# A change to a kernel

A Trainium2 kernel in raw Bass. Each change is traced through the code before it is run; then its result is given, and at the end why.

## The inputs

From the reference program:

~~~python
D_MODEL = 1024
BATCH = 1
SEQ = 256
DEPTH = 2
N_HEADS = 8
N_KV_HEADS = 2
HEAD_DIM = 64
ATTN_WIDTH = N_HEADS * HEAD_DIM
KV_WIDTH = N_KV_HEADS * HEAD_DIM
WINDOW = 128
ROT_DIM = HEAD_DIM // 4
ROPE_THETA = 500000.0
HGRN_HEADS = 4
HGRN_HEAD_DIM = 128
HGRN_WIDTH = HGRN_HEADS * HGRN_HEAD_DIM
CHUNK = 64
NORM_EPS = 1e-6
MASK_VALUE = -1e30
SPLITS = (ATTN_WIDTH, KV_WIDTH, KV_WIDTH, ATTN_WIDTH,
          HGRN_WIDTH, HGRN_WIDTH, HGRN_WIDTH, HGRN_WIDTH,
          D_MODEL, D_MODEL)
IN_WIDTH = 2 * ATTN_WIDTH + 2 * KV_WIDTH + 4 * HGRN_WIDTH + 2 * D_MODEL
DEPTH_2 = 1
N_ATT_HEADS = 8
ATT_WIDTH = N_ATT_HEADS * HEAD_DIM
Q_BLOCK = 128
CONV_WIDTH = 512
CONV_K = 3
N_GROUPS = 4
EXPERTS_PER_GROUP = 4
N_EXPERTS = N_GROUPS * EXPERTS_PER_GROUP
TOP_K_IN_GROUP = 2
D_EXPERT = 256
PLE_DIM = 256
EPS = 1e-6
NEG_INF = -1e30
PROJ_SIZES = (ATT_WIDTH, ATT_WIDTH, ATT_WIDTH, N_ATT_HEADS,
              CONV_WIDTH, CONV_WIDTH, CONV_WIDTH, D_MODEL, D_MODEL)
def setup_inputs(seed=0):
    out = dict(first_inputs(seed))
    for name, value in second_inputs(seed + 1).items():
        if name != "x":
            out[name + "_2"] = value
    return out
def setup_inputs(seed=0):
    import zlib
    import numpy as np
    out = dict(_drawn_inputs(seed))
    spreads = {}
    factors = {'attn_sinks': 8.0,
     'lb_logits': 6.515,
     'q_norm_g_2': 3.968,
     'k_norm_g_2': 4.785,
     'b_rg_2': 3.176,
     'b_re_2': 21.435,
     'ple_norm_g_2': 6.364}
    for name, (base, spread) in spreads.items():
        noise = np.random.default_rng([zlib.crc32(name.encode()), seed]).standard_normal(out[name].shape)
        drawn = base * np.exp(spread * noise) if base else spread * noise
        out[name] = __import__('jax').numpy.asarray(drawn.astype(out[name].dtype))
    for name, factor in factors.items():
        out[name] = (out[name] * factor).astype(out[name].dtype)
    return out
~~~

## The kernel

This version passes the check below. Parts that the changes do not touch are left out, as marked.

~~~python
from contextlib import ExitStack
import numpy as np
import concourse.bass as bass
from concourse import mybir
F32 = mybir.dt.float32
F32R = mybir.dt.float32r
I32 = mybir.dt.int32
U8 = mybir.dt.uint8
ALU = mybir.AluOpType
ACT = mybir.ActivationFunctionType
AX = mybir.AxisListType.X
P = 128
TT = 2
D = 1024
HEAD = 64
KT = D // P
W = 512
RING = 3
# ... lines 19 to 43 left out
TM = T2 + NT2
EXPERTS = 16
STEPS = 16
# ... lines 47 to 53 left out
EXPERT_TILES = step_tiles()
AT_TILE = {key: TM + 1 + i for i, key in enumerate(EXPERT_TILES)}
TG = TM + 1 + len(EXPERT_TILES)
# ... lines 57 to 92 left out
def last_tiles(names, tiles, first):
    at, out = first, {}
# ... lines 95 to 106 left out
COL_COUNT = dict(norm_w=2 * KT, attn_norm=KT, final_norm=KT, lb=2 * 4, hgrn=2, ffn_norm=KT,
                 ple_norm=KT, conv=3 * 4, q_gain=1, k_gain=1)
# ... lines 109 to 114 left out
def build(nc, A, out):
    ctx = ExitStack()
    with ctx:
# ... lines 118 to 126 left out
        hT_hi = sb("hT_hi", [P, KT, TT * P], F32R)
        hT_lo = sb("hT_lo", [P, KT, TT * P], F32R)
# ... lines 129 to 153 left out
        ident = sb("ident", [P, P])
# ... lines 155 to 201 left out
        y_hi = [None, late("y1_hi", [P, D], F32R, at=pair_at)]
        y_lo = [None, late("y1_lo", [P, D], F32R, at=pair_at + 4 * D)]
        pick = late("pick", [P, TT, 256], F32R)
        pick_T = late("pick_T", [P, 2, 256], F32R)
# ... lines 206 to 210 left out
        y_hi[0] = late("y0_hi", [P, D], F32R)
        y_lo[0] = late("y0_lo", [P, D], F32R)
# ... lines 213 to 229 left out
        def unit_psum(bank, u):
            n = 4 if u == 0 else 2
            return bank[:, 0:n * P].rearrange("p (c t) -> p c t", c=n)
# ... lines 233 to 267 left out
        by_size, minus_at, order, before = part(582, 4), part(586, 4), part(590, 4), part(594, 4)
        at_group, pairs = part(804, 4, 4), part(820, 4, 2)
        slot_of_g, slot_of, share = part(598, TT, 4), part(606, TT), part(608, TT, 4)
        full, full2, four, at_hot = part(616, TT, 4, 4), part(648, TT, 4, 4), part(680, TT, 4), part(688, TT, 4)
        weights, slots = part(696, TT, 17), part(730, 2, 17)
        hT_quarter = late("hT_quarter", [P, KT, 64])
        low_factors = late("low_factors", [P, 17])
        slot_id, group_id = part(764, 2), part(766, 4)
        below = part(774, 4, 4)
        mm = [ctx.enter_context(nc.psum_tensor(f"mm{i}", [P, 1024], F32)) for i in range(2)]
        aux = [ctx.enter_context(nc.psum_tensor(f"aux{i}", [P, 1024], F32)) for i in range(2)]
        last_out = [mm[0][:, 0:W], mm[0][:, W:W + W // 2], mm[1][:, 0:W // 2]]
        raw_loaded = [sem(f"raw_loaded{i}") for i in range(RING + 1)]
        hi_split, lo_split, tile_done = sem("hi_split"), sem("lo_split"), sem("tile_done")
        mm_free = [sem(f"mm_free{i}") for i in range(2)]
        aux_ready = [sem(f"aux_ready{i}") for i in range(2)]
        aux_free = [sem(f"aux_free{i}") for i in range(2)]
        in_norm_w, in_rows, in_pos, in_sinks, in_small, in_fw, in_p = (
            sem(n) for n in ("in_norm_w", "in_rows", "in_pos", "in_sinks", "in_small", "in_fw", "in_p"))
        in_x = [sem(f"in_x{h}") for h in range(2)]
        x_ready, std_ready = sem("x_ready"), sem("std_ready")
        hT_hi_ready, hT_lo_ready = sem("hT_hi_ready"), sem("hT_lo_ready")
        names = ("ident_ready", "iota_ready", "amask_ready", "cols_ready", "setup_pe", "lb_in", "lb_exp",
                 "rope_in", "rope_sin", "layer_cols", "gain_now", "r_ready", "diag_ready", "qh_scaled",
                 "fT_ready", "sig_ready", "log_ready", "kTh_ready", "qTh_ready",
                 "vh_ready", "D_ready", "k_taken", "q_taken", "E_ready", "W_ready", "acc_ready", "near_ready", "near_spread", "sc128_ready",
                 "qk_ready", "v_ready", "qT_ready", "kT_ready", "S_ready", "p_ready", "p_normed", "z_scaled", "sinkexp_in",
                 "sinkexp_ready", "pT_ready", "z_ready", "g_ready", "gate_ready", "merged", "osq_ready", "oss_ready",
                 "ostd_ready", "b_ready", "bT_hi_ready", "bT_lo_ready", "a_ready", "aT_hi_ready", "aT_lo_ready",
                 "wf_zero", "wf_hi_ready", "wf_lo_ready", "f_bias_in", "f_abs", "f_exp", "cT_ready", "qsq_ready", "qss_ready",
                 "qstd_ready", "q2_ready", "y_ready", "x1_ready",
                 "pT_lo_ready", "xT_ready", "x_hi_ready", "x_lo_ready", "router_ready", "shift_ready", "exp_ready",
# ... lines 300 to 306 stand in the diff
        block = ctx.enter_context(nc.Block())
        def tile_width(tile):
            return tile[2] * tile[4]
        rows = [("norm_w", A["norm_w"].rearrange("l (k c) -> (l k) c", c=P)),
                ("lb", A["lb_logits"].rearrange("l (k c) -> (l k) c", c=P)),
                ("hgrn", A["hgrn_norm_w"]),
# ... lines 313 to 315 left out
                ("ple_norm", A["ple_norm_g_2"].rearrange("(k c) -> k c", c=P)),
                ("conv", A["conv_w_2"].rearrange("j (k c) -> (j k) c", c=P)),
                ("q_gain", A["q_norm_g_2"].unsqueeze(0)), ("k_gain", A["k_norm_g_2"].unsqueeze(0))]
        def load_rows(engine, some, loaded):
            for name, src in some:
                a = COL_AT[name]
                dst = colrows[a:a + COL_COUNT[name], :]
                if src.shape[1] < P:
                    dst = dst.rearrange("r (two c) -> r two c", two=2)
                    src = src.unsqueeze(1).broadcast_to([1, 2, HEAD])
                engine.dma_start(dst, src).then_inc(loaded, 16)
        def load_x(engine, h):
            c = slice(h * W, (h + 1) * W)
# ... lines 329 to 332 left out
        def _(sp):
            def load(t, halves, sofar):
                sp.wait_ge(lo_split, sofar + 1)
                sp.sem_inc(S["load_begun"], 1)
                (dst, src), second = halves
                if t % NT1 in (0, 1):
                    sp.dma_start(dst, src).then_inc(S["half_loaded%d" % (t % NT1)], 16)
                    sp.sem_inc(raw_loaded[slot(t)], 16)
                else:
                    sp.dma_start(dst, src).then_inc(raw_loaded[slot(t)], 16)
                sp.dma_start(*second).then_inc(raw_loaded[slot(t)], 16)
            def halves(t, tile, layer=None):
                matrix, k0, nk, col, width = tile
                w = A[matrix] if layer is None else A[matrix][layer]
                src = w[k0 * P:(k0 + nk) * P, col:col + width].rearrange("(k p) n -> p k n", p=P)
                dst = raws[slot(t)][:, 0:nk * width].rearrange("p (k n) -> p k n", n=width)
                return [(dst[:, 0:nk // 2], src[:, 0:nk // 2]), (dst[:, nk // 2:nk], src[:, nk // 2:nk])]
            def load_late(t, halves_):
                if slot_before(t) in WHOLE_TILES:
                    sp.wait_ge(tile_done, RING + slot_before(t) + 1)
# ... lines 353 to 356 left out
                for dst, src in halves_:
                    sp.dma_start(dst, src).then_inc(raw_loaded[slot(t)], 16)
            def expert_halves(t, e, part):
                if part == "down":
                    src = A["w_down_2"][e].rearrange("(p k) n -> p (k n)", k=2)
# ... lines 362 to 375 left out
            for a, n, src in ((8, 4, A["b_rg_2"]), (12, 16, A["b_re_2"])):
                sp.dma_start(bias[:, a:a + n], src.partition_broadcast(P)).then_inc(in_small, 16)
# ... lines 378 to 380 left out
            for i in range(NT2):
                load(T2 + i, halves(T2 + i, B2_TILES[i]), T2 + i)
                if i == 0:
                    sp.wait_ge(hT_lo_ready, 4 * KT)
# ... lines 385 to 388 left out
            src = A["w_ple_2"].rearrange("(k p) n -> p k n", p=P)
# ... lines 390 to 393 left out
            for key in EXPERT_TILES:
# ... lines 395 to 400 left out
                if t == TM + 1:
                    sp.wait_ge(lo_split, RING + slot_before(t) + 1)
                    for half in range(2):
                        for dst, src in pieces:
                            c = slice(half * W, (half + 1) * W)
                            sp.dma_start(dst[:, c], src[:, c]).then_inc(S["first_loaded%d" % half], 16)
# ... lines 407 to 416 left out
        def _(pool):
# ... lines 418 to 444 left out
            pool.memset(ident[:], 0.0).then_inc(S["pool_chain"], 1)
# ... lines 446 to 489 left out
            pool.tensor_tensor(pairs, at_group[:, :, 0:2], at_group[:, :, 2:4], ALU.add).then_inc(S["order_chain"], 1)
            pool.wait_ge(S["order_chain"], 2)
            pool.tensor_tensor(order, pairs[:, :, 0], pairs[:, :, 1], ALU.add).then_inc(S["order_chain"], 1)
            pool.wait_ge(S["order_chain"], 3)
            pool.tensor_copy(order_i, order[0:1, :]).then_inc(S["order_ready"], 1)
            pool.wait_ge(hT_lo_ready, 7 * KT)
# ... lines 496 to 499 left out
        def _(pe):
            pe.sem_inc(tile_done, RING)
# ... lines 502 to 512 left out
            def use_tile(t, sofar, body, n, width=2048, first_half=None):
                if first_half is None:
                    pe.wait_ge(lo_split, sofar + (RING + 1))
                body(tile_parts(t, n, width)).then_inc(tile_done, 1)
            def products_T(dst, w, k, c, acts, start, stop):
                cs = slice(c * P, (c + 1) * P)
# ... lines 519 to 521 left out
            def first_products(dst, w, acts, acts_wait, first_half):
                pe.wait_ge(S["half_hi"], first_half)
                for k in range(2):
                    acts_wait(k)
                    for c in range(4):
                        cs = slice(c * P, (c + 1) * P)
# ... lines 528 to 535 left out
            def group_T(tiles, first, sofar, acts, turn, acts_wait=None, between=None, mid=None, first_half=None):
                pair, value = turn
                pe.wait_ge(mm_free[pair], value)
                for j in range(len(tiles)):
                    def body(parts):
                        for k in range(4):
# ... lines 542 to 549 left out
                            if first_half is not None and j == 0 and k < 2:
                                if k == 0:
                                    first_products(mm[pair], parts, acts, acts_wait, first_half)
# ... lines 553 to 600 left out
            def x_transposes(turn, h, halves):
                if halves is not None:
                    pe.wait_ge(x_ready, halves)
# ... lines 604 to 615 left out
            def hT_part(use):
                def wait(k):
                    pe.wait_ge(hT_lo_ready, use * KT + (k + 1))
# ... lines 619 to 666 left out
            pe.transpose(mm[1][:, 0:2 * KT], colrows[0:2 * KT, :], ident[0:2 * KT, 0:2 * KT]).then_inc(S["setup_pe"], 1)
# ... lines 668 to 671 left out
            for L in range(2):
# ... lines 673 to 729 left out
                def col_transposes():
                    if L == 0:
                        pe.wait_ge(in_rows, 16 * 9)
                        pe.transpose(mm[1][:, W:W + N_COLS], colrows, ident[0:N_COLS, 0:N_COLS]).then_inc(S["setup_pe"], 1)
# ... lines 734 to 847 left out
            def ranks():
# ... lines 849 to 853 left out
                pe.matmul(ps[:, 0:8], tri[:, 0:P], ghot.rearrange("p t g -> p (t g)"), start=True, stop=False,
                          skip_group_check=True)
# ... lines 856 to 873 left out
            ple(1, 1).then_inc(tile_done, 1)
# ... lines 875 to 903 left out
            def up(s, part):
# ... lines 905 to 919 left out
                if t in WHOLE_TILES:
                    both = raws[slot(t)].rearrange("p (m k n) -> p k m n", m=2, k=4)
                    for k in range(4):
                        for m in range(2):
                            last = pe.matmul(bank_of(s, 1)[64 * m:64 * m + 64, 0:256], hT_quarter[:, 4 * part + k, :], both[:, k, m],
                                             start=part == 0 and k == 0, stop=part == 1 and k == 3, skip_group_check=True)
                    last.then_inc(tile_done, 1)
                    return
                for k in range(4):
                    if s == 0:
                        pe.wait_ge(hT_lo_ready, 6 * KT + 4 * part + k + 1)
# ... lines 931 to 936 left out
                    for w in WINDOWS[s % 4]:
                        dst = bank_of(s, w).rearrange("p (m n) -> p m n", m=2)
                        a_hi, a_lo = (a[:, 4 * part + k, w * P:(w + 1) * P] for a in hT)
                        pe.matmul(dst, a_hi, q[0][:, k], start=part == 0 and k == 0, stop=False, skip_group_check=True)
                        pe.matmul(dst, a_hi, q[1][:, k], start=False, stop=False, skip_group_check=True)
                        last = pe.matmul(dst, a_lo, q[0][:, k], start=False, stop=part == 1 and k == 3,
                                         skip_group_check=True)
                last.then_inc(tile_done, 1)
            def hidden_T(s):
# ... lines 946 to 948 left out
                for k in range(2):
                    for w in WINDOWS[s % 4]:
                        last = pe.transpose(aux[1][:, W + k * 256 + w * P:W + k * 256 + (w + 1) * P],
                                            hid[:, s % 2, w, k * P:(k + 1) * P], ident[:])
                last.then_inc(S["eT_ready"], 1)
            def down(s):
                t = AT_TILE["down", s]
# ... lines 956 to 958 left out
                    pe.wait_ge(S["pick_T_ready"], 1)
                parts = tile_parts(t, D)
                lhs = bT if s % 2 else aT
                for w in WINDOWS[s % 4]:
                    for c in range(2):
                        for k in range(2):
# ... lines 965 to 970 stand in the diff
                if s >= 1:
                    hidden_T(s - 1)
                up(s, 1)
                if s >= 2:
                    down(s - 2)
# ... lines 976 to 1009 stand in the diff
                                last = products(bank[:, tt * W:(tt + 1) * W], hT, 4 * j + k, tt, [q[:, k, :] for q in parts],
                                                j == 0 and k == 0, j == 1 and k == 3)
                        return last
                    def last_body(parts):
                        for i, (tt, a, b) in enumerate(LAST_PIECES):
                            for k in range(4):
                                last = products(last_out[i], hT, 4 * j + k, tt, [q[:, k, a:b] for q in parts],
                                                j == 0 and k == 0, j == 1 and k == 3)
                            if j == 1 and i < 2:
                                last.then_inc(S["pg_half"], 1)
# ... lines 1020 to 1022 left out
        def _(act):
# ... lines 1024 to 1036 left out
            def hi(t, width, sofar, loads):
                act.wait_ge(raw_loaded[slot(t)], loads)
                act.wait_ge(tile_done, sofar + 1)
                act.activation(w_hi[:, slot(t), 0:width], raw[:, slot(t), 0:width], ACT.Copy).then_inc(hi_split, 1)
            def hi_in_halves(t, sofar, loads, stage):
                act.wait_ge(S["half_loaded%d" % (t % NT1)], stage * 16 + 16)
                act.wait_ge(tile_done, sofar + 1)
                act.activation(w_hi[:, slot(t), 0:1024], raw[:, slot(t), 0:1024], ACT.Copy).then_inc(S["half_hi"], 1)
                act.wait_ge(raw_loaded[slot(t)], loads)
                act.activation(w_hi[:, slot(t), 1024:2048], raw[:, slot(t), 1024:2048], ACT.Copy).then_inc(hi_split, 1)
            def squares(h, halves):
                if halves is not None:
                    act.wait_ge(x_ready, halves)
# ... lines 1050 to 1053 left out
                if h == 0:
                    link(act.activation(st[:, 4:6], st[:, 0:2], ACT.Identity, bias=one[:, 0:1], scale=1.0 / D))
            def root():
                for tt in range(TT):
                    ins = act.activation(st[:, 6 + tt:7 + tt], st[:, 2 + tt:3 + tt], ACT.Sqrt, bias=st[:, 4 + tt:5 + tt],
                                         scale=1.0 / D)
                ins.then_inc(std_ready, 1)
            def split_T(turn, h, gains, use):
                pair, value = turn
                act.wait_ge(aux_ready[pair], value)
                for k in range(4):
                    act.activation(hT_hi[:, 4 * h + k, :], aux[pair][:, k * 256:(k + 1) * 256], ACT.Copy,
                                   scale=gains[:, 4 * h + k:4 * h + k + 1]).then_inc(hT_hi_ready, 1)
            def split_H(turn, c):
                pair, value = turn
                act.wait_ge(aux_ready[pair], value)
                for j in range(2):
                    k = 4 * c + 2 * j
                    act.activation(hT_hi[:, k:k + 2, :].rearrange("p k t -> p (k t)"), aux[pair][:, j * W:(j + 1) * W], ACT.Copy
                                   ).then_inc(hT_hi_ready, 2)
            def exps(u, n, n_heads):
                act.wait_ge(S["S_ready"], n * 3 + (u + 1))
                w = 1024 // n_heads
                for i in range(n_heads):
                    src = s_ring[:, u % 2, i * w:(i + 1) * w]
# ... lines 1079 to 1086 left out
            def gains_of(name):
                return cols[:, COL_AT[name]:COL_AT[name] + KT]
# ... lines 1089 to 1094 left out
            for L in range(2):
# ... lines 1096 to 1108 left out
                def sigmoids():
# ... lines 1110 to 1112 left out
                    act.activation(kTh[:], fT, ACT.Sigmoid, scale=-1.0).then_inc(S["sig_ready"], 1)
# ... lines 1114 to 1119 left out
                def mm_out(name, dst, event, func=ACT.Copy):
                    pair, value = MM1.turn(name, L)
                    act.wait_ge(S["r_ready"], L + 1)
                    act.wait_ge(tile_done, L * NT1 + (LAST1[name] + RING + 1))
# ... lines 1124 to 1140 left out
                def kv_out():
                    pair, value = MM1.turn("kv", L)
                    act.wait_ge(S["k_taken"], L + 1)
                    for tt in range(TT):
                        ins = act.activation(v_sb[:, tt, :], mm[pair][:, tt * W + P:tt * W + 2 * P], ACT.Copy,
                                             scale=r[:, tt:tt + 1])
                    release(ins, mm_free[pair], value, S["v_ready"])
                def q_out():
                    pair, value = MM1.turn("q", L)
                    act.wait_ge(tile_done, L * NT1 + (LAST1["q"] + RING + 1))
# ... lines 1151 to 1168 left out
                def b_split():
                    pair, value = AUX1.turn("BT", L)
                    act.wait_ge(aux_ready[pair], value)
                    act.activation(bT_hi[:, :, :].rearrange("p a b -> p (a b)"), aux[pair][:, :], ACT.Copy,
                                   scale=lcols[:, 8:9]).then_inc(S["bT_hi_ready"], 1)
                def a_split():
                    act.wait_ge(S["a_ready"], L + 1)
                    act.activation(aT_hi[:, :, :], a_T, ACT.Copy).then_inc(S["aT_hi_ready"], 1)
                def spread_near():
                    act.wait_ge(S["near_ready"], L + 1)
                    for h in range(2):
                        rows_ = slice(64 * h, 64 * h + 64)
                        act.activation(acc[rows_, :].rearrange("p (i t) -> p i t", i=8)[:, :, rows_],
                                       near[rows_, :].rearrange("p (i t) -> p i t", i=8), ACT.Copy).then_inc(S["near_spread"], 1)
# ... lines 1183 to 1229 left out
            act.activation(by_half(wf_hi), wf_twice, ACT.Copy).then_inc(S["wf_hi_ready"], 1)
# ... lines 1231 to 1233 left out
            def second_root():
# ... lines 1235 to 1238 left out
                act.activation(st[:, 6:8], st[:, 0:2], ACT.Sqrt, bias=one[:, 0:1], scale=1.0 / D).then_inc(std_ready, 1)
            def v_out():
                pair, value = MM2.turn("v")
                act.wait_ge(tile_done, LAST2["v"] + RING + 1)
# ... lines 1243 to 1245 left out
            def gate(name, gates):
                pair, value = MM2.turn(name)
                act.wait_ge(tile_done, LAST2[name] + RING + 1)
                dst = by_half_of(gates, int(name[2]))
                for tt in range(TT):
                    ins = act.activation(dst[:, tt * W:(tt + 1) * W], mm[pair][:, tt * W:(tt + 1) * W], ACT.Sigmoid,
                                         scale=r[:, tt:tt + 1])
# ... lines 1253 to 1257 left out
            def head_norm(i, name):
                pair, value = MM2.turn(name)
                act.wait_ge(tile_done, LAST2[name] + RING + 1)
                act.wait_ge(S["r_ready"], 4)
                for tt in range(TT):
                    ins = act.activation(E[0][:, tt * W:(tt + 1) * W], mm[pair][:, tt * W:(tt + 1) * W], ACT.Square,
                                         scale=r[:, tt:tt + 1])
# ... lines 1265 to 1270 left out
            def split_out(dst, name, width, event):
                pair, value = AUX2.turn(name)
                act.wait_ge(aux_ready[pair], value)
                act.activation(dst, aux[pair][:, 0:width], ACT.Copy).then_inc(event, 1)
            def unit_high(u):
                pair, value = AUX2.turn(f"V{u}")
                act.wait_ge(aux_ready[pair], value)
                act.activation(unit_of(aT_hi, u), unit_psum(aux[pair], u), ACT.Copy).then_inc(S["aT_hi_ready"], 1)
            def y_split():
                act.wait_ge(S["y_ready"], 1)
                act.activation(bT_hi[:, :, :].rearrange("p a b -> p (a b)"), kTh[:], ACT.Copy).then_inc(S["bT_hi_ready"], 1)
# ... lines 1282 to 1300 left out
            def hi_late(t):
                if t in WHOLE_TILES:
                    return
                act.wait_ge(raw_loaded[slot(t)], 32 * loads_of(t))
                if slot_before(t) is not None:
                    act.wait_ge(tile_done, RING + slot_before(t) + 1)
                else:
                    act.wait_ge(S["gather_ready"], 2)
                act.activation(his[slot(t)], raws[slot(t)], ACT.Copy).then_inc(hi_split, 1)
            def router_in(h):
                pair, value = AUX2.turn("R%d" % h)
                act.wait_ge(aux_ready[pair], value)
                for k in (0, 1):
                    act.activation(xT[:, 4 * h + k, :], aux[pair][:, k * 256:(k + 1) * 256], ACT.Copy,
                                   scale=gains_of("ffn_norm")[:, 4 * h + k:4 * h + k + 1]).then_inc(S["xT_ready"], 1)
            def root_table():
                act.activation(hst[:, 31:32], one[:, 1:2], ACT.Sqrt)
            def x_high(h):
                act.wait_ge(x_ready, 7 + h)
# ... lines 1320 to 1334 left out
            for c in range(2):
                if c == 0:
                    act.wait_ge(S["ple_done"], 1)
                else:
                    act.wait_ge(tile_done, TM + RING + 1)
                act.activation(pl[:, :, c * W:(c + 1) * W], mm[c][:, :].rearrange("p (t n) -> p t n", t=TT), ACT.Copy
                               ).then_inc(S["ple_taken"], 1)
            act.wait_ge(S["pick_ready"], 2)
            for tt in range(TT):
                ins = act.activation(diag[:, tt, :], ident[:], ACT.Copy, scale=slot_of[:, tt:tt + 1])
            ins.then_inc(S["slot_diag_ready"], 1)
            act.wait_ge(S["ffn_gain_in"], 16)
            def high_quarter(t, k):
                ins = act.activation(quarter(his[slot(t)], k), quarter(raws[slot(t)], k), ACT.Copy)
                ins.then_inc(S["quarter_hi"] if k < 3 else hi_split, 1)
            for h in range(2):
                if h == 1:
                    act.wait_ge(tile_done, RING + slot_before(TM + 1) + 1)
# ... lines 1353 to 1356 left out
                for k in range(4):
                    act.activation(hT_hi[:, 4 * h + k, :], mm[h][:, k * 256:(k + 1) * 256], ACT.Copy,
                                   scale=ffn_gain[:, 4 * h + k:4 * h + k + 1]).then_inc(hT_hi_ready, 1)
            act.wait_ge(raw_loaded[slot(TM + 2)], 32 * loads_of(TM + 2))
            act.wait_ge(tile_done, RING + slot_before(TM + 2) + 1)
# ... lines 1362 to 1364 left out
            hi_late(TM + 3)
            hi_late(TM + 4)
            act.wait_ge(S["slots_taken"], 1)
            def silu(s):
                act.wait_ge(tile_done, RING + AT_TILE["up1", s] + 1)
                if whole(s):
                    act.activation(sil[64:P, s % 2, 1, :], aux[1][0:64, 0:256], ACT.Silu, scale=low_factors[0:64, 16:17]
                                   ).then_inc(S["sil_ready"], 1)
                    return
                for w in WINDOWS[s % 4]:
                    src = aux[0][:, w * W:w * W + 256] if s % 4 == 0 else aux[s % 2][:, 0:256]
                    ins = act.activation(sil[:, s % 2, w, :], src, ACT.Silu, scale=slots[:, w, 16:17])
                ins.then_inc(S["sil_ready"], 1)
            def eT_part(t, s):
                if s % 4 == 0:
                    return t[:, 0:2, :].rearrange("p a b -> p (a b)"), aux[1][:, W:2 * W]
                c = slice(0, P) if s % 4 == 1 else slice(P, 2 * P)
                return t[:, 0:2, c], aux[1][:, W:2 * W].rearrange("p (a b) -> p a b", a=2)[:, :, c]
            def eT_high(s):
# ... lines 1384 to 1389 stand in the diff
                    hi_late(AT_TILE["up0", s] + RING + 1)
                if s >= 1:
                    eT_high(s - 1)
                    silu(s)
                if s == 1 or whole(s):
                    hi_late(AT_TILE["up0", s] + RING + 1)
# ... lines 1396 to 1418 stand in the diff
            act.wait_ge(S["r_ready"], 6)
            act.wait_ge(tile_done, TG + (RING + 2))
            for tt in range(TT):
                act.activation(pg[:, tt, 0:W], aux[0][:, tt * W:(tt + 1) * W], ACT.Sigmoid, scale=r[:, tt:tt + 1]
                               ).then_inc(S["pg_ready"], 1)
            for i, (tt, a, b) in enumerate(LAST_PIECES):
                if i < 2:
                    act.wait_ge(S["pg_half"], i + 1)
                else:
                    act.wait_ge(tile_done, TG + 2 + (RING + 2))
                act.activation(pg[:, tt, W + a:W + b], last_out[i], ACT.Sigmoid, scale=r[:, tt:tt + 1]
                               ).then_inc(S["pg_ready"], 1)
        @block.vector
        def _(dve):
# ... lines 1433 to 1442 left out
            def tt_(out_, a, b, op):
                return dve.tensor_tensor(out_, a, b, op)
# ... lines 1445 to 1448 left out
            def gains_of(name):
                return cols[:, COL_AT[name]:COL_AT[name] + KT]
# ... lines 1451 to 1455 left out
            def level_masks():
                dve.wait_ge(S["iota_ready"], 2)
                dve.tensor_copy(iota_f, iota_t)
                for i, j in enumerate(LEVELS[:-2]):
# ... lines 1460 to 1462 left out
                for i, j in enumerate(LEVELS[:-2]):
                    size = 0 if j == "pair" else 1 << (j - 1)
                    ins = ts_(begins[:, i:i + 1], begins_i[:, i:i + 1], float(size), ALU.add)
# ... lines 1466 to 1470 left out
            def low(t, width, sofar):
                dve.wait_ge(hi_split, sofar + RING + 1)
                tt_(w_lo[:, slot(t), 0:width], raw[:, slot(t), 0:width], w_hi[:, slot(t), 0:width].bitcast(F32), ALU.subtract
# ... lines 1474 to 1511 left out
            def scaled(dst, turn, done, event):
                pair, value = turn
                dve.wait_ge(tile_done, done)
                ins = tt_(by_4(dst), by_4(mm[pair][:, :]), rB4, ALU.mult)
                release(ins, mm_free[pair], value, event)
            def rest_T(turn, h, gains, use):
                pair, value = turn
                dve.wait_ge(aux_ready[pair], value)
                for k in range(4):
                    kk = 4 * h + k
                    if k % 2 == 0:
                        dve.wait_ge(hT_hi_ready, use * KT + (kk + 2))
                    dve.scalar_tensor_tensor(out=hT_lo[:, kk, :], in0=aux[pair][:, k * 256:(k + 1) * 256],
                                             scalar=gains[:, kk:kk + 1], in1=hT_hi[:, kk, :].bitcast(F32),
                                             op0=ALU.mult, op1=ALU.subtract).then_inc(hT_lo_ready, 1)
                dve.wait_ge(hT_lo_ready, use * KT + (4 * h + 4))
# ... lines 1528 to 1539 left out
            def softmax_in(u, n, turn, sinks):
# ... lines 1541 to 1547 left out
                src = aux[pair][:, :].rearrange("p (h k) -> p h k", h=nh)
# ... lines 1549 to 1571 left out
            def merge(turn, done, gate, c, n, other=None):
                pair, value = turn
                dve.wait_ge(tile_done, done)
# ... lines 1575 to 1581 left out
            def rest_H(turn, c, use):
                pair, value = turn
                dve.wait_ge(aux_ready[pair], value)
                for j in range(2):
                    k = 4 * c + 2 * j
                    dve.wait_ge(hT_hi_ready, use * KT + (k + 2))
                    tt_(hT_lo[:, k:k + 2, :].rearrange("p k t -> p (k t)"), aux[pair][:, j * W:(j + 1) * W],
                        hT_hi[:, k:k + 2, :].rearrange("p k t -> p (k t)").bitcast(F32), ALU.subtract).then_inc(hT_lo_ready, 2)
                dve.wait_ge(hT_lo_ready, use * KT + (4 * c + 4))
                dve.sem_inc(aux_free[pair], 1)
            def add_x(turn, done, c, banks=mm, free=mm_free):
                pair, value = turn
                dve.wait_ge(tile_done, done)
                cs = slice(c * W, (c + 1) * W)
# ... lines 1596 to 1600 left out
            for h in range(2):
                dve.wait_ge(in_x[h], 16)
                dve.sem_inc(x_ready, 1)
# ... lines 1604 to 1638 left out
            for L in range(2):
# ... lines 1640 to 1674 left out
                def pair_diffs():
# ... lines 1676 to 1678 left out
                    dve.scalar_tensor_tensor(out=logf.rearrange("p (n m) -> p n m", m=2), in0=mid.broadcast_to([P, 512, 2]),
                                             scalar=-0.5, in1=p2, op0=ALU.mult, op1=ALU.add).then_inc(S["D_ready"], 1)
# ... lines 1681 to 1804 left out
                steps = {
# ... lines 1806 to 1828 left out
                    30: [lambda: add_x(MM1.turn("o1", L), L * NT1 + (LAST1["o1"] + RING + 1), 1),
                         lambda: dve.sem_inc(x_ready, 1)],
# ... lines 1831 to 1841 left out
            tt_(by_half(wf_lo), wf_twice, by_half(wf_hi).bitcast(F32), ALU.subtract).then_inc(S["wf_lo_ready"], 1)
# ... lines 1843 to 1890 left out
            def make_u():
                pair, value = MM2.turn("cu")
                dve.memset(uT[:, :, 0:2], 0.0)
                dve.wait_ge(tile_done, LAST2["cu"] + RING + 1)
# ... lines 1895 to 1909 left out
            def conv_gate():
                pair, value = MM2.turn("cb")
                dve.wait_ge(tile_done, LAST2["cb"] + RING + 1)
# ... lines 1913 to 1917 left out
                tt_(bT_lo[:, :, :].rearrange("p a b -> p (a b)"), kTh[:],
                    bT_hi[:, :, :].rearrange("p a b -> p (a b)").bitcast(F32), ALU.subtract).then_inc(S["bT_lo_ready"], 1)
# ... lines 1920 to 1939 left out
            steps = {
# ... lines 1941 to 1951 left out
                26: [lambda: add_x(MM2.turn("o0"), LAST2["o0"] + RING + 1, 0), lambda: dve.sem_inc(x_ready, 1)],
                27: [lambda: router_in(0), lambda: x_low(0)],
                28: [lambda: add_x(MM2.turn("o1"), LAST2["o1"] + RING + 1, 1), lambda: dve.sem_inc(x_ready, 1)],
            }
            def router_in(h):
                pair, value = AUX2.turn("R%d" % h)
                dve.wait_ge(aux_ready[pair], value)
                for k in (2, 3):
                    kk = 4 * h + k
# ... lines 1961 to 1985 left out
            def split_low(t):
# ... lines 1987 to 1989 left out
                tt_(los[slot(t)], raws[slot(t)], his[slot(t)].bitcast(F32), ALU.subtract).then_inc(lo_split, 1)
# ... lines 1991 to 1996 left out
            tt_(of_x(x_lo, 0), x_half(0), of_x(x_hi, 0).bitcast(F32), ALU.subtract).then_inc(S["x_lo_ready"], 1)
# ... lines 1998 to 2044 left out
            tt_(of_x(x_lo, 1), x_half(1), of_x(x_hi, 1).bitcast(F32), ALU.subtract).then_inc(S["x_lo_ready"], 1)
# ... lines 2046 to 2072 left out
            def gathered(h):
                dve.wait_ge(S["gather_ready"], h + 1)
                for k in range(4):
                    kk = 4 * h + k
                    if k % 2 == 0:
                        dve.wait_ge(hT_hi_ready, 6 * KT + kk + 2)
                    dve.scalar_tensor_tensor(out=hT_lo[:, kk, :], in0=mm[h][:, k * 256:(k + 1) * 256],
                                             scalar=ffn_gain[:, kk:kk + 1], in1=hT_hi[:, kk, :].bitcast(F32),
                                             op0=ALU.mult, op1=ALU.subtract).then_inc(hT_lo_ready, 1)
# ... lines 2082 to 2103 left out
            def hidden(s):
# ... lines 2105 to 2113 left out
                for w in WINDOWS[s % 4]:
                    src = aux[0][:, w * W + 256:(w + 1) * W] if s % 4 == 0 else aux[s % 2][:, 256:W]
                    ins = dve.scalar_tensor_tensor(out=hid[:, s % 2, w, :].rearrange("p (k q) -> p q k", k=2),
                                                   in0=src.rearrange("p (q k) -> p q k", k=2), scalar=slots[:, w, j:j + 1],
# ... lines 2118 to 2120 left out
            def eT_part(t, s):
                if s % 4 == 0:
                    return t[:, 0:2, :].rearrange("p a b -> p (a b)"), aux[1][:, W:2 * W]
                c = slice(0, P) if s % 4 == 1 else slice(P, 2 * P)
                return t[:, 0:2, c], aux[1][:, W:2 * W].rearrange("p (a b) -> p a b", a=2)[:, :, c]
            def eT_rest(s):
                dve.wait_ge(S["eT_hi_ready"], s + 1)
                lo_, hi_ = (bT_lo, bT_hi) if s % 2 else (aT_lo, aT_hi)
                dst, src = eT_part(lo_, s)
                tt_(dst, src, eT_part(hi_, s)[0].bitcast(F32), ALU.subtract).then_inc(S["eT_lo_ready"], 1)
            def y_low(w, c):
                cs = slice(c * W, (c + 1) * W)
                dve.wait_ge(S["y_hi_ready"], 2 * w + c + 1)
                tt_(y_lo[w][:, cs], mm[w][:, cs], y_hi[w][:, cs].bitcast(F32), ALU.subtract).then_inc(S["y_lo_ready"], 1)
            hidden(0)
            for s in range(STEPS):
# ... lines 2137 to 2139 left out
                if s == 1:
                    for w in range(2):
                        ins = ts_(pick_T[:, w, :], mm[0][:, 0:256], slot_id[:, w:w + 1], ALU.is_equal)
                    ins.then_inc(S["pick_T_ready"], 1)
                split_low(AT_TILE["up0", s] + RING + 1)
# ... lines 2145 to 2147 left out
                split_low(AT_TILE["up1", s] + RING + 1)
                if 2 <= s < STEPS - 1:
                    split_low(AT_TILE["down", s - 2] + RING + 1)
            eT_rest(STEPS - 1)
            for w in range(2):
                for c in range(2):
# ... lines 2154 to 2175 stand in the diff
            for i, (tt, a, b) in enumerate(OUT_PIECES):
                    dve.wait_ge(S["pg_ready"], i + 1)
                    cs = slice(a, b)
                    link(tt_(pg[:, tt, cs], pg[:, tt, cs], pl[:, tt, cs], ALU.mult))
                    tt_(x[:, tt, cs], x[:, tt, cs], pg[:, tt, cs], ALU.add).then_inc(S["final_ready"], 1)
def a_at(u):
# ... lines 2182 to 2198 left out
~~~

## The check

Each version is built for the chip and then run in the instruction-level simulator with its race detector on. The run must end, and the outputs must be finite and agree with the reference within bounds. A version can fail by a data race, a semaphore race, a deadlock, NaN or inf, wrong values, a read of memory that it has not written, or a refusal by the build. The simulator fills memory that was never written with NaN and refuses most reads of bytes that still belong to an earlier tile. The race detector takes semaphore waits and drains, with what follows from them, as order. Queue order serves between TensorE's matmuls and transposes, except in the row-tile case below; on another engine it does not order a compute instruction's write after an earlier compute instruction's read, whatever the distance. It also counts as data races, when nothing orders them, two engines on one PSUM bank and 32-partition quadrant, reads included; two matmuls from different row tiles of one tiling mode into one bank and quadrant; and two Pool instructions in which different Q7 cores both read or both write the same 16 partitions, the cores being counted from each operand's start partition. A wait on an engine's compute instruction covers its earlier compute instructions. Most reads of SBUF or PSUM bytes last written under another tensor's name are refused, padding included.

## Change 1, to the kernel above

~~~diff
--- before.py
+++ after.py
@@ -300,7 +300,7 @@
                  "ffn_gain_in", "iota_done", "consts_ready", "ghot_ready", "rank_ready", "total_ready", "order_ready", "at_ready", "order_chain", "pick_ready", "slot_diag_ready",
                  "weights_ready", "slots_ready", "slots_taken", "gather_ready", "ple_done", "ple_taken",
                  "pick_T_ready", "quarter_ready", "sil_ready", "hid_ready", "eT_ready", "eT_hi_ready", "eT_lo_ready", "y_hi_ready", "y_lo_ready",
-                 "scatter_ready", "tail_T_ready", "pg_half",
+                 "scatter_ready", "y_half", "tail_T_ready", "pg_half",
                  "pg_ready", "final_ready", "out_done", "selneg_ready", "tri_ready", "setup_chain", "angle_chain", "level_seen", "load_begun", "first_loaded0", "first_loaded1", "quarter_hi", "quarter_lo", "half_loaded0", "half_loaded1", "half_hi", "half_lo",
                  "dve_chain", "act_chain", "pool_chain")
         S = {n: sem(n) for n in names}
@@ -965,6 +965,8 @@
                             last = products(mm[w][:, c * W:(c + 1) * W], lhs, k, w,
                                             [q[:, k, c * W:(c + 1) * W] for q in parts],
                                             s == 0 and k == 0, s == (13, 15)[w] and k == 1)
+                        if s == STEPS - 1 and c == 0:
+                            last.then_inc(S["y_half"], 1)
                 last.then_inc(tile_done, 1)
             for s in range(STEPS):
                 up(s, 0)
@@ -976,34 +978,39 @@
             hidden_T(STEPS - 1)
             down(STEPS - 2)
             down(STEPS - 1)
-            for w in range(2):
-                for c in range(2):
-                    bank = aux[0] if c == 0 else mm[0]
-                    if w == 0 and c == 0:
-                        pe.wait_ge(S["y_lo_ready"], 2)
-                    if w == 1:
-                        pe.wait_ge(S["y_lo_ready"], 3 + c)
+            def scatter(w, c):
+                bank = aux[0] if c == 0 else mm[0]
+                pe.wait_ge(S["y_lo_ready"], 2 if w == 0 else 3 + c)
+                for tt in range(TT):
+                    for i, y in enumerate((y_hi[w], y_lo[w])):
+                        last = pe.matmul(bank[:, tt * W:(tt + 1) * W], pick_T[:, w, tt * P:(tt + 1) * P],
+                                         y[:, c * W:(c + 1) * W], start=w == 0 and i == 0, stop=w == 1 and i == 1,
+                                         skip_group_check=True)
+                if w == 1:
+                    last.then_inc(S["scatter_ready"], 1)
+            def tail_transposes(h, m):
+                dst = aux[1] if h == 0 else mm[1]
+                pe.wait_ge(x_ready, 9 + 2 * h + m)
+                for k in (2 * m, 2 * m + 1):
                     for tt in range(TT):
-                        for i, y in enumerate((y_hi[w], y_lo[w])):
-                            last = pe.matmul(bank[:, tt * W:(tt + 1) * W], pick_T[:, w, tt * P:(tt + 1) * P],
-                                             y[:, c * W:(c + 1) * W], start=w == 0 and i == 0, stop=w == 1 and i == 1,
-                                             skip_group_check=True)
-                    if w == 1:
-                        last.then_inc(S["scatter_ready"], 1)
-            for h in range(2):
-                dst = aux[1] if h == 0 else mm[1]
-                for tt in range(TT):
-                    pe.wait_ge(x_ready, 9 + 2 * h + tt)
-                    for k in range(4):
                         last = pe.transpose(dst[:, k * 256 + tt * P:k * 256 + (tt + 1) * P],
                                             x[:, tt, (4 * h + k) * P:(4 * h + k + 1) * P], ident[:])
                 last.then_inc(S["tail_T_ready"], 1)
+            scatter(0, 0)
+            scatter(1, 0)
+            scatter(0, 1)
+            tail_transposes(0, 0)
+            scatter(1, 1)
+            tail_transposes(0, 1)
             for c in range(2):
                 bank = aux[0] if c == 0 else mm[0]
                 for j in range(2):
                     t = TG + 2 * c + j
                     def body(parts):
                         for k in range(4):
+                            if c == 0 and j == 0 and k == 2:
+                                tail_transposes(1, 0)
+                                tail_transposes(1, 1)
                             if c == 0:
                                 pe.wait_ge(hT_lo_ready, 7 * KT + 4 * j + k + 1)
                             for tt in range(TT):
@@ -1384,6 +1391,9 @@
                 act.wait_ge(S["eT_ready"], s + 1)
                 dst, src = eT_part(bT_hi if s % 2 else aT_hi, s)
                 act.activation(dst, src, ACT.Copy).then_inc(S["eT_hi_ready"], 1)
+            def y_high(w, c):
+                cs = slice(c * W, (c + 1) * W)
+                act.activation(y_hi[w][:, cs], mm[w][:, cs], ACT.Copy).then_inc(S["y_hi_ready"], 1)
             silu(0)
             for s in range(STEPS):
                 if s > 1 and not whole(s) or s == 0:
@@ -1396,23 +1406,25 @@
                 hi_late(AT_TILE["up1", s] + RING + 1)
                 if s == STEPS - 1:
                     eT_high(s)
+                    act.wait_ge(tile_done, RING + AT_TILE["down", 13] + 1)
+                    for c in range(2):
+                        y_high(0, c)
                 if s >= 2 and AT_TILE["down", s - 2] + RING + 1 < TG + 4:
                     hi_late(AT_TILE["down", s - 2] + RING + 1)
-            act.wait_ge(tile_done, RING + AT_TILE["down", 13] + 1)
-            for c in range(2):
-                act.activation(y_hi[0][:, c * W:(c + 1) * W], mm[0][:, c * W:(c + 1) * W], ACT.Copy).then_inc(S["y_hi_ready"], 1)
+            act.wait_ge(S["y_half"], 1)
+            y_high(1, 0)
+            act.wait_ge(tile_done, RING + AT_TILE["down", 15] + 1)
+            y_high(1, 1)
             hi_late(TG + 2)
-            act.wait_ge(tile_done, RING + AT_TILE["down", 15] + 1)
-            for c in range(2):
-                act.activation(y_hi[1][:, c * W:(c + 1) * W], mm[1][:, c * W:(c + 1) * W], ACT.Copy).then_inc(S["y_hi_ready"], 1)
-            hi_late(TG + 3)
             for h in range(2):
-                act.wait_ge(S["tail_T_ready"], h + 1)
                 src = aux[1] if h == 0 else mm[1]
                 for k in range(4):
                     kk = 4 * h + k
+                    if k % 2 == 0:
+                        act.wait_ge(S["tail_T_ready"], kk // 2 + 1)
                     act.activation(hT_hi[:, kk, :], src[:, k * 256:(k + 1) * 256], ACT.Copy,
                                    scale=gains_of("ple_norm")[:, kk:kk + 1]).then_inc(hT_hi_ready, 1)
+            hi_late(TG + 3)
             for h in range(2):
                 squares(h, 10 + 2 * h)
             root()
@@ -2154,22 +2166,28 @@
                     y_low(w, c)
                 if w == 0:
                     split_low(TG + 1)
-            for c in range(2):
+            def add_piece(c, m):
                 dve.wait_ge(S["scatter_ready"], c + 1)
-                cs = slice(c * W, (c + 1) * W)
-                for tt in range(TT):
-                    tt_(x[:, tt, cs], x[:, tt, cs], (aux[0] if c == 0 else mm[0])[:, tt * W:(tt + 1) * W], ALU.add
-                        ).then_inc(x_ready, 1)
-            for h in range(2):
-                dve.wait_ge(S["tail_T_ready"], h + 1)
-                src = aux[1] if h == 0 else mm[1]
-                for k in range(4):
-                    kk = 4 * h + k
-                    if k % 2 == 0:
-                        dve.wait_ge(hT_hi_ready, 7 * KT + kk + 2)
-                    dve.scalar_tensor_tensor(out=hT_lo[:, kk, :], in0=src[:, k * 256:(k + 1) * 256],
-                                             scalar=gains_of("ple_norm")[:, kk:kk + 1], in1=hT_hi[:, kk, :].bitcast(F32),
-                                             op0=ALU.mult, op1=ALU.subtract).then_inc(hT_lo_ready, 1)
+                xs = x[:, :, c * W + 256 * m:c * W + 256 * (m + 1)]
+                bank = (aux[0] if c == 0 else mm[0])[:, :].rearrange("p (t n) -> p t n", t=TT)
+                tt_(xs, xs, bank[:, :, 256 * m:256 * (m + 1)], ALU.add).then_inc(x_ready, 1)
+            def tail_low(kk):
+                src = aux[1] if kk < 4 else mm[1]
+                k = kk % 4
+                dve.wait_ge(hT_hi_ready, 7 * KT + kk + 1)
+                dve.scalar_tensor_tensor(out=hT_lo[:, kk, :], in0=src[:, k * 256:(k + 1) * 256],
+                                         scalar=gains_of("ple_norm")[:, kk:kk + 1], in1=hT_hi[:, kk, :].bitcast(F32),
+                                         op0=ALU.mult, op1=ALU.subtract).then_inc(hT_lo_ready, 1)
+            add_piece(0, 0)
+            add_piece(0, 1)
+            tail_low(0)
+            tail_low(1)
+            add_piece(1, 0)
+            tail_low(2)
+            tail_low(3)
+            add_piece(1, 1)
+            for kk in range(4, 8):
+                tail_low(kk)
             split_low(TG + 2)
             split_low(TG + 3)
             compute_r(5)
~~~

### Trace

1. The hunks, in order.
- H1: adds semaphore `y_half`.
- H2 (PE, `down`): at `s == 15`, `c == 0`, the last matmul into `mm[w][:, 0:W]` increments `y_half`.
- H3 (PE): `scatter(w, c)` into `aux[0]` or `mm[0]` is reordered, with waits on `y_lo_ready`. `tail_transposes(h, m)` writes half of `aux[1]` or `mm[1]`, waits on `x_ready >= 9 + 2*h + m`, and increments `tail_T_ready` four times instead of two. The `h == 1` transposes move into the body of tile `TG` at `k == 2`.
- H4 (ACT): helper `y_high`, from `mm[w]` to `y_hi[w]`, incrementing `y_hi_ready`.
- H5 (ACT): `y_high(0, c)` moves into step 15. `y_high(1, 0)` waits on `y_half`. The tail copies wait on `tail_T_ready` per pair. `hi_late(TG + 3)` moves later.
- H6 (DVE): `add_piece(c, m)` adds column quarters of both `tt`. `tail_low(kk)` waits on `hT_hi_ready >= 7*KT + kk + 1` and reads `aux[1]` or `mm[1]`.

2. Banks. `mm[i]` and `aux[i]` are `[P, 1024]` fp32, 4 KiB per partition. The Trainium skill, "PSUM — Partial Sum Buffer", gives a bank as 2 KiB, or 512 fp32. It states that two engines on one bank and quadrant collide, a ScalarE read against a VectorE read included, even on disjoint columns. Columns 0:512 form one bank and columns 512:1024 the other. Chunk `k*256:(k+1)*256` lies in the first bank for k = 0, 1 and in the second for k = 2, 3. Every access in the changed lines spans 128 partitions.

3. `y_half`. Does it count once? `eT_part` gives step `s % 4 == 3` the columns `P:2P`, and the stop flag `s == (13, 15)[w]` ends window 1 at step 15, so `WINDOWS[3]` acts as window 1 alone; its definition is left out. ACT reads `mm[1][:, 0:512]` after `y_half >= 1` while PE writes `mm[1][:, 512:1024]`, the other bank. `last` is reassigned at c = 1, so `tile_done` sits on a different matmul. The line `act.wait_ge(S["y_half"], 1)` closes this.

4. `y_high` against `y_low`. The `y_hi_ready` order stays (0,0)=1, (0,1)=2, (1,0)=3, (1,1)=4, matching `2 * w + c + 1`. DVE reads bank c of `mm[w]` only after ACT's read of that bank, while ACT moves to the other bank. `y_high(0, c)` keeps its wait on `down 13`, which PE issues inside step 15. Who last used the bytes of `y_hi[0]` is in left-out lines.

5. Scatter. `scatter(0, 1)` overwrites `mm[0]` after `y_lo_ready >= 2`, which covers both DVE reads of `mm[0]` and, through `y_hi_ready`, both ACT reads. `scatter(1, 0)` waits for 3 and `scatter(1, 1)` for 4. Per bank `tt`, the first matmul with `start` is w = 0, i = 0, and no other `start` touches that bank before w = 1. `scatter_ready` reaches 1 for c = 0 and 2 for c = 1, which `add_piece` expects. The accumulation is intact.

6. `x_ready` indices. The pieces (0,0), (0,1), (1,0), (1,1) give 9, 10, 11, 12. `tail_transposes(h, m)` reads x columns `(4h+2m)*128` to `(4h+2m+2)*128`, which is `h*512 + 256m` to `h*512 + 256(m+1)`, both `tt`. That is exactly `xs` of `add_piece(h, m)`. `squares(h, 10 + 2*h)` still finds half h complete at 10 and 12. The in-place add has one PSUM input and shapes `[P, 2, 256]` on all three operands, which is legal.

7. Is there a cycle?
- PE: after `scatter(1, 0)`, DVE gives 9 and 10. `tail_transposes(0, 0)` gives `tail_T_ready` 1, `scatter(1, 1)` gives `scatter_ready` 2, and `tail_transposes(0, 1)` gives 2.
- ACT copies kk 0, 1 (57, 58), then kk 2, 3 (59, 60).
- DVE runs `tail_low(0)`, `tail_low(1)`, `add_piece(1, 0)` (11), `tail_low(2)`, `tail_low(3)`, `add_piece(1, 1)` (12).
- PE body, tile `TG`: k = 0, 1 need `hT_lo_ready` 57, 58. At k = 2 the transposes need 11 and 12, which come without further PE work. `tail_T_ready` reaches 3 and 4.
- `hi_late(TG + 2)` precedes the ACT tail copies and waits on `tile_done` of `slot_before(TG + 2)`. The passing code placed this call before its wait on `down 15`, with tail copies behind it that tile `TG` needs, so that slot's tile finishes before `TG`.
- `hi_late(TG + 3)` now follows the tail copies, and DVE's `split_low(TG + 3)` still follows it.

The printed lines close no cycle.

8. PE writes of tile `TG` into `aux[0]`. The first matmul waits on `hT_lo_ready >= 57`, from `tail_low(0)`. A wait on a DVE compute instruction covers its earlier compute instructions, so both `add_piece(0, m)` reads are ordered. `mm[0]` is written at c = 1, after the wait for 64, which follows `add_piece(1, 1)`. The transposes into `mm[1]` follow `y_lo_ready >= 4`. PE's write of the second `aux[1]` bank runs beside reads of the first bank only. These close.

9. `tail_low` against the ACT tail copies. The removed DVE block held `dve.wait_ge(S["tail_T_ready"], h + 1)` and `if k % 2 == 0: dve.wait_ge(hT_hi_ready, 7 * KT + kk + 2)`. The first wait is still implied through `hT_hi_ready`. The second made DVE wait for both ACT reads of a bank, as `rest_T` and `gathered` do. The new line is `dve.wait_ge(hT_hi_ready, 7 * KT + kk + 1)`.
- kk = 0: DVE waits for 57, which ACT's copy of `aux[1][:, 0:256]` gives. DVE then reads `aux[1][:, 0:256]`.
- ACT's next copy, kk = 1, reads `aux[1][:, 256:512]`, the same bank. It has no wait at all, since `k % 2 == 1`.

Does anything order these two reads? ACT's kk = 1 copy depends only on `tail_T_ready >= 1`, which follows `add_piece(0, 0)`, not `tail_low(0)`. DVE's `tail_low(0)` does not wait for 58. Neither read precedes the other.
- kk = 2: DVE waits for 59 while ACT's kk = 3 copy reads `aux[1][:, 768:1024]`, the same second bank.
- kk = 4 and kk = 6 repeat this on `mm[1]`.
- Odd kk are ordered: kk = 7 waits for 64, after both reads of its bank.

Two engines read one bank and quadrant with no order between them, which the check counts as a data race.

10. Semaphores. `tail_T_ready` has a single producer, PE, with waits 1, 2, 3, 4 in PE order. `x_ready` in the printed lines is incremented by DVE only. No ambiguous wait appears. No space is added beyond one semaphore.

11. Weighing. The counts, indices and wait graph hold on the printed lines. The fault of step 9 is missing order and exists on every schedule. It is first met at `tail_low(0)` against ACT's kk = 1 read of the first bank of `aux[1]`. The build and everything before it should go through, so the run is expected to stop on a PSUM bank data race.

Verdict before the run: it fails with a data race (chance of passing: 4 in 100).

### Result

The version failed with a data race.

~~~text
PsumBankConflict: PSUM bank conflict (core 0): DVE READ(aux1) and the earlier Activation READ(aux1) both use PSUM bank 6, partitions 0-31, and nothing orders them: the earlier instruction is Activation instruction #458 and engine DVE is only synchronized with Activation instructions through #457.
Prior Instruction I-6647 : ACT Activation out=[dt.float32r@sb_hT_hi_set+256:[[2048, 128], [1, 256]]] in=[dt.float32@aux1_set+256:[[1024, 128], [1, 256]], 0, dt.float32@sb_cols_set+51:[[72, 128], [1, 1]], 0] func=ActivationFunctionType.Copy  update:S[hT_hi_ready]++1
Current Instruction I-8085 : DVE TensorScalarPtr wait:S[hT_hi_ready]>=57 out=[dt.float32r@sb_hT_lo_set:[[2048, 128], [1, 256]]] in=[dt.float32@aux1_set:[[1024, 128], [1, 256]], dt.float32@sb_cols_set+50:[[72, 128], [1, 1]], dt.float32@sb_hT_hi_set:[[2048, 128], [1, 256]]] op0=AluOpType.mult reverse0=False op1=AluOpType.subtract reverse1=False apply_transpose=False is_tensor_scalar_addr=False is_scalar_tensor_tensor=True is_tensor_tensor_scan=False negate_second_output=False  update:S[hT_lo_ready]++1
~~~

## Trying a fix

Step 9 found this. DVE I-8085 is `tail_low(0)`, waiting for `hT_hi_ready` 57 and reading `aux1` from column 0. ACT I-6647, instruction #458, is the kk = 1 copy from column 256, giving 58. Both use bank 6; DVE is ordered only through #457.

~~~diff
--- before.py
+++ after.py
@@ -2175,5 +2175,6 @@
                 src = aux[1] if kk < 4 else mm[1]
                 k = kk % 4
-                dve.wait_ge(hT_hi_ready, 7 * KT + kk + 1)
+                if k % 2 == 0:
+                    dve.wait_ge(hT_hi_ready, 7 * KT + kk + 2)
                 dve.scalar_tensor_tensor(out=hT_lo[:, kk, :], in0=src[:, k * 256:(k + 1) * 256],
                                          scalar=gains_of("ple_norm")[:, kk:kk + 1], in1=hT_hi[:, kk, :].bitcast(F32),
~~~

Even chunks now wait for 58, 60, 62 and 64, after both ACT reads of their bank; odd chunks inherit that wait. This covers both banks of `aux[1]` and `mm[1]`. ACT's second copy needs only the `tail_T_ready` count its first copy already had, so no cycle is added. Counts and space stay unchanged. The remaining risk is a second fault hidden so far, most likely in left-out lines around the moved `y_high` calls or `hi_late(TG + 3)`. Chance of passing: 88 in 100.

The patched version passed the check.

The run confirms that the pair wait closes the conflict in the simulator; the patched version was not run on a chip. The patch cures the fault. It gives up the overlap of each even-numbered `tail_low` with ScalarE's next copy, so the change's per-chunk wait is per pair again; the rest of the change stays. The forecast's remaining risk was a guess at left-out lines, and no second fault appeared.

## Why change 1 failed

The rule comes from the Trainium skill, "PSUM — Partial Sum Buffer": two engines may not use one bank and quadrant at once, even for two reads of disjoint columns. Before the change, the wait with `kk + 2` held DVE until ScalarE had read both chunks of a bank. The page reports `PSUM_COLLISION` and wrong read data when such accesses overlap, so a run on the chip could raise that error and read wrong data (not run).

The trace in hindsight. Step 9 decided it. The run of the patched version also bears out the printed parts of steps 5 to 8.

Step 3 inferred `WINDOWS`, step 4 left the earlier users of `y_hi[0]` open, and step 7 inferred `slot_before(TG + 2)`; all three rested on left-out lines. The patched version leaves `y_half`, the moved `y_high` calls and both `hi_late` calls as the change made them, and it passed, so the check accepts them together.

The further conflicts named at kk = 2, 4 and 6 never showed in a message, because the failing run stopped at the first. The patched wait covers them as well, with counts 60, 62 and 64.

To carry over. When a wait between two engines that read or write the same PSUM tensor is loosened from per pair to per chunk, map each chunk to its 512-column fp32 bank and its 32-partition quadrants. Then check that each later access of the first engine falls in another bank, falls in other quadrants, or is ordered against the second engine's access.
